# A change to a kernel

A Trainium2 kernel in raw Bass. Each change is traced through the code before it is run; then its result is given, and at the end why.

## The inputs

From the reference program:

~~~python
D_MODEL = 1024
BATCH = 1
SEQ = 256
DEPTH = 4
N_MIXERS = 3
EPS = 1e-6
SB_HEAD_DIM = 64
SB_HEADS = D_MODEL // SB_HEAD_DIM
Q_BLOCK = 128
CHUNK = 128
SG_WIDTH = D_MODEL
SG_GROUPS = 8
SG_HEAD_DIM = SG_WIDTH // SG_GROUPS
SSM_GROUP = 16
SSM_GROUPS = D_MODEL // SSM_GROUP
SSM_STATE = 64
DT_MIN = 1e-3
DT_MAX = 1e-1
D_FF = 2816
CONV_K = 3
N_A = (DEPTH + 2) // 3
N_B = (DEPTH + 1) // 3
N_C = DEPTH // 3
DEPTH_2 = 1
HEAD_DIM = 64
ROPE_DIM = HEAD_DIM // 4
ROPE_THETA = 500000.0
NORM_EPS = 1e-6
ATTN_SCALE = HEAD_DIM ** -0.5
NSA_HEADS = 8
NSA_GROUPS = 2
NSA_REP = NSA_HEADS // NSA_GROUPS
CMP_LEN = 32
CMP_STRIDE = 16
CMP_HIDDEN = 256
SEL_BLOCK = 64
SEL_TOPN = 8
WINDOW = 512
WIN_QBLOCK = 128
NSA_QCHUNK = 64
MOBA_HEADS = 8
MOBA_BLOCK = 256
MOBA_TOPK = 3
MOBA_QCHUNK = 16
PAD_MULT = 256
D_FF_2 = ((-(-8 * D_MODEL // 3)) + 255) // 256 * 256
PLE_DIM = 256
IN_COLS = sum(IN_SPLITS)
IN_CUTS = tuple(int(c) for c in np.cumsum(IN_SPLITS)[:-1])
def setup_inputs(seed=0):
    out = dict(first_inputs(seed))
    for name, value in second_inputs(seed + 1).items():
        if name != "x":
            out[name + "_2"] = value
    return out
def setup_inputs(seed=0):
    import zlib
    import numpy as np
    out = dict(_drawn_inputs(seed))
    spreads = {}
    factors = {'sg_norm_g': 2.926,
     'ssm_lam_re': 8.0,
     'ssm_log_dt': 2.749,
     'ssm_b_re': 3.601,
     'ssm_b_im': 3.583,
     'ssm_c_re': 3.63,
     'ssm_c_im': 3.501,
     'ffn_conv_b': 4.392,
     'nsa_q_gain_2': 6.33,
     'nsa_kc_gain_2': 8.0,
     'nsa_ks_gain_2': 8.0,
     'nsa_kw_gain_2': 8.0,
     'nsa_pe_k_2': 8.0,
     'nsa_pe_v_2': 3.957,
     'moba_q_gain_2': 6.347,
     'moba_k_gain_2': 7.138,
     'g_ple_2': 3.645}
    for name, (base, spread) in spreads.items():
        noise = np.random.default_rng([zlib.crc32(name.encode()), seed]).standard_normal(out[name].shape)
        drawn = base * np.exp(spread * noise) if base else spread * noise
        out[name] = __import__('jax').numpy.asarray(drawn.astype(out[name].dtype))
    for name, factor in factors.items():
        out[name] = (out[name] * factor).astype(out[name].dtype)
    return out
~~~

## The kernel

This version passes the check below. Parts that the changes do not touch are left out, as marked.

~~~python
from contextlib import ExitStack
import numpy as np
import concourse.bass as bass
from concourse import mybir
ALU = mybir.AluOpType
ACT_F = mybir.ActivationFunctionType
AX = mybir.AxisListType
F32 = mybir.dt.float32
F32R = mybir.dt.float32r
I32 = mybir.dt.int32
P = 128
T = 256
# ... lines 13 to 18 left out
NRAW = 4
NHL = 3
# ... lines 21 to 57 left out
class Signals:
    def __init__(self):
        self.handle, self.count, self.value, self.final = {}, {}, {}, False
    def up(self, name, *key, by=1):
        of = SEMAPHORE.get(name, name)
        n = self.count.get(of, 0) + by
        self.count[of] = n
        assert self.value.get((name, key), n if self.final else None) == (n if self.final else None), (name, key)
        self.value[name, key] = n
        return self.handle.get(of), by
    def on(self, name, *key):
        return SEMAPHORE.get(name, name), self.value[name, key] if self.final else 0
    def settle(self, handles):
        self.handle, self.count, self.final = handles, {}, True
class Nop:
    def then_inc(self, sem, by):
        return self
# ... lines 75 to 78 left out
    def wait_ge(self, name, value):
        if self.e is not None and self.seen.get(name, 0) < value:
            self.seen[name] = value
            self.e.wait_ge(self.sig.handle[name], value)
# ... lines 83 to 86 left out
    def activation(self, *a, **k):
        return NOP if self.e is None else self.e.activation(*a, **k)
    def preload_act_table_set(self, *a, **k):
        return NOP if self.e is None else self.e.preload_act_table_set(*a, **k)
    def tensor_tensor(self, *a, **k):
        return NOP if self.e is None else self.e.tensor_tensor(*a, **k)
# ... lines 93 to 112 left out
    def dma_start(self, *a, **k):
        return NOP if self.e is None else self.e.dma_start(*a, **k)
# ... lines 115 to 126 left out
def weight_plan(A):
    plan = []
    def tile(key, src, k, n):
        plan.append((key, src, k, n))
# ... lines 131 to 142 left out
        up, dn = (A["ffn_w_up"][l], A["ffn_w_down"][l]) if l < 4 else (A["w_ffn_in_2"][0], A["w_ffn_out_2"][0])
# ... lines 144 to 146 left out
                    tile(("up", l, s, blk), rows(up, 0, 8, s * DFF + blk * 256, s * DFF + (blk + 1) * 256), 8, 256)
# ... lines 148 to 181 left out
    def ple():
        tile(("pp",), rows(A["w_ple_proj_2"][0], 0, 2, 0, D), 2, D)
        for c in range(4):
            tile(("pg", c), rows(A["w_ple_gate_2"][0], 0, 8, c * 256, (c + 1) * 256), 8, 256)
    stick("stick0", 0), ffn(0), gating(), ffn(1), s5(), ffn(2), stick("stick1", 1), ffn(3), second(), ffn(4), ple()
# ... lines 187 to 189 left out
class Net:
    def __init__(self, nc, A, out, stack):
        self.nc, self.A, self.out = nc, A, out
        self.sig = Signals()
        self.up, self.on = self.sig.up, self.sig.on
        def sb(name, shape, dt=F32):
            return stack.enter_context(nc.sbuf_tensor(name, shape, dt))
        self.raw = [sb(f"raw{i}", [P, 2048]) for i in range(NRAW)]
        self.whi = [sb(f"whi{i}", [P, 2048], F32R) for i in range(NHL)]
        self.wlo = [sb(f"wlo{i}", [P, 2048], F32R) for i in range(NHL)]
        self.x = sb("xres", [P, 2, D])
        self.xh = sb("xh", [P, KT, T], F32R)
        self.xl = sb("xl", [P, KT, T], F32R)
        self.oh = sb("oh", [P, KT, T], F32R)
        self.ol = sb("ol", [P, KT, T], F32R)
        self.ar = sb("arena", [P, 10240])
        self.ar2 = sb("arena2", [P, 9216])
        self.ident = sb("ident", [P, P])
        self.ntri = sb("ntri", [P, P])
        self.nones = sb("nones", [P, P])
        self.gt = sb("gt", [P, 112])
        self.cv = sb("cv", [P, 704])
        self.sm = sb("sm", [P, 640])
        self.p2 = sb("p2", [P, 512])
        self.hpi = sb("hpi", [P, 1])
        self.mhalf = sb("mhalf", [P, 64])
        self.B = [stack.enter_context(nc.psum_tensor(f"ps{i}", [P, 512], F32)) for i in range(8)]
        self.tabs = nc.dram_tensor("tabs", [8, P, 2048], F32, kind="Internal").ap()
        self.tabv = self.tabs.rearrange("j p (q c t) -> j p q c t", q=4, c=2)
        self.smalls, self.sm_used = {}, 0
        self.plan = weight_plan(A)
        self.index = {key: i for i, (key, _, _, _) in enumerate(self.plan)}
        self.jk = carve(self.ar, 8192, 2, D)
        self.cst = carve(self.ar2, 8192, 7, P)
        self.wsS = carve(self.ar2, 7168, 8, P)
        self.wsT = carve(self.ar2, 6144, 8, P)
    def small(self, name, n):
        if name not in self.smalls:
            self.smalls[name] = self.sm[:, self.sm_used:self.sm_used + n]
            self.sm_used += n
            assert self.sm_used <= 640
        return self.smalls[name]
    def gcol(self, i):
        return self.gt[:, i:i + 1]
    def loads(self, sp):
        for i, (key, src, k, n) in enumerate(self.plan):
# ... lines 236 to 242 stand in the diff
        last = min(self.index[key] + ahead, len(self.plan) - 1)
# ... lines 244 to 249 stand in the diff
            ac.activation(self.whi[i % NHL][:, 0:k * n], self.raw[i % NRAW][:, 0:k * n], ACT_F.Copy).then_inc(*self.up("hi", i))
            self.hi_done += 1
    def cut_lo(self, dv, key, ahead=NHL - 1):
        last = min(self.index[key] + ahead, len(self.plan) - 1)
        while self.lo_done <= last:
# ... lines 255 to 260 stand in the diff
            self.lo_done += 1
    def tile(self, pe, *key):
        i = self.index[key]
# ... lines 264 to 270 stand in the diff
        pe.matmul(o, ah, bh, start=first, stop=False)
        pe.matmul(o, ah, bl, start=False, stop=False)
        return pe.matmul(o, al, bh, start=False, stop=last)
    def feat_major(self, pe, w, m, nk, o, ah, al, k0=0, xl_of=None, ol_of=None):
# ... lines 275 to 280 stand in the diff
                           k == 0, k == nk - 1)
        return ins
    def tok_major(self, pe, w, nk, k0, nK, ah, al, outs, n, xl_of=None):
        if xl_of is not None:
            pe.wait_ge(*self.on("xl", xl_of, k0 + nk - 1))
        for k in range(nk):
            for t in range(2):
                for j in range(len(outs[t])):
                    ts = slice(t * P, (t + 1) * P)
                    ins = self.mm3(pe, outs[t][j], ah[:, k0 + k, ts], al[:, k0 + k, ts], w[0][:, k, j * n:(j + 1) * n],
                                   w[1][:, k, j * n:(j + 1) * n], k0 + k == 0, k0 + k == nK - 1)
        return ins
    def into_residual(self, pe, w, k0, key, st, first, final):
        outs = [[self.B[4 + 2 * t + j][:, :] for j in range(2)] for t in range(2)]
        hi, lo = (self.xh, self.xl) if st == "second" else (self.oh, self.ol)
        def part(k, t, j):
            return self.mm3(pe, outs[t][j], hi[:, k0 + k, t * P:(t + 1) * P], lo[:, k0 + k, t * P:(t + 1) * P],
                            w[0][:, k, j * 512:(j + 1) * 512], w[1][:, k, j * 512:(j + 1) * 512], first and k == 0, final and k == 1)
        if final:
            for t in range(2):
                for j in range(2):
                    part(0, t, j)
                    ins = part(1, t, j)
                    if (t, j) != (1, 1):
                        ins.then_inc(*self.up("sum", st, t, j))
            ins.then_inc(*self.up("tile", *key))
            return
        for k in range(2):
            for t in range(2):
                for j in range(2):
                    ins = part(k, t, j)
        ins.then_inc(*self.up("tile", *key))
    def add_residual(self, dv, st, nxt, key):
        for t in range(2):
            for j in range(2):
                xs, b = self.x[:, t, j * 512:(j + 1) * 512], self.B[4 + 2 * t + j]
                if (t, j) == (1, 1):
                    self.rstd(dv, nxt, 0)
                    dv.wait_ge(*self.on("tile", *key))
                    dv.tensor_tensor(xs[:, 0:256], b[:, 0:256], xs[:, 0:256], ALU.add).then_inc(*self.up("x_half", nxt))
                    dv.tensor_tensor(xs[:, 256:512], b[:, 256:512], xs[:, 256:512], ALU.add).then_inc(*self.up("x_new", nxt, 1, 1))
                else:
                    dv.wait_ge(*self.on("sum", st, t, j))
                    dv.tensor_tensor(xs, b[:, :], xs, ALU.add).then_inc(*self.up("x_new", nxt, t, j))
# ... lines 325 to 349 left out
    def setup_sp(self, sp):
        xin = self.A["x"].rearrange("b (t p) d -> p (b t) d", p=P)
        for j in range(2):
            for t in range(2):
                c = slice(j * 512, (j + 1) * 512)
                sp.dma_start(self.x[:, t, c], xin[:, t, c]).then_inc(*self.up(f"x_in{t}{j}", by=16))
        pst = self.ar[:, 0:P]
        sp.dma_start(pst[0:64, :], self.A["norm_g"].rearrange("a b (k p) -> (a b k) p", p=P)).then_inc(*self.up("gains_in", by=16))
# ... lines 358 to 361 left out
    def gains_dve(self, dv):
        dv.wait_ge(*self.on("gains_turned"))
        dv.tensor_copy(self.gt[:, 0:64], self.B[0][:, 0:64]).then_inc(*self.up("gains"))
    NORM_BANKS = {"stick0": (4, 5, 0, 1, 2, 3, 6, 7), "stick1": (4, 5, 0, 1, 2, 3, 6, 7), "s5": (4, 5, 0, 1, 2, 3, 6, 7),
                  "ffn2": (0, 1, 4, 5, 6, 7, 2, 3), "ple": (4, 5, 6, 7)}
# ... lines 367 to 378 left out
    def wait_x(self, e, st, t, j, half=False):
        if st == "stick0":
# ... lines 381 to 385 left out
    def norm_act(self, ac, st, gcol, more=None):
        ss = self.small("ss" + st, 5)
        for t in range(2):
            for j in range(2):
                last = t == j == 1
                c = slice(j * 512, 768 if last else (j + 1) * 512)
# ... lines 392 to 400 left out
    def turned_act(self, ac, st, gcol):
# ... lines 402 to 405 left out
        for kt in range(KT):
            b, c = self.turned_at(st, kt)
            ac.wait_ge(*self.on("x_turned", st, kt // n))
            ac.activation(self.xh[:, kt, :], b[:, c:c + 256], ACT_F.Copy, scale=self.gcol(gcol + kt)).then_inc(*self.up("xh", st, kt))
    def rstd_dve(self, dv, st, t):
# ... lines 411 to 424 left out
        if st == "stick0":
            dv.wait_ge(*self.on("const", "ident"))
        dv.tensor_scalar(dg[:, t, :], self.ident[:, :], rs[:, t:t + 1], 32.0, ALU.mult, ALU.mult).then_inc(*self.up("scaled", st, t))
    def rstd_pool(self, po, st):
        rs = self.small("rs" + st, 6)
        for t in range(2):
            po.wait_ge(*self.on("part", st, t))
            if st == "stick0":
                po.wait_ge(*self.on("const", "mhalf"))
            po.tensor_tensor(rs[:, t:t + 1], rs[:, 2 + t:3 + t], self.mhalf[:, 0:1], ALU.pow).then_inc(*self.up("rstd", st, t))
    def turned_dve(self, dv, st, gcol):
        n = KT // len(self.norm_banks(st))
        for kt in range(KT):
            b, c = self.turned_at(st, kt)
            dv.wait_ge(*self.on("xh", st, n * (kt // n) + n - 1))
            dv.scalar_tensor_tensor(self.xl[:, kt, :], b[:, c:c + 256], self.gcol(gcol + kt), self.xh[:, kt, :].bitcast(F32),
                                    ALU.mult, ALU.subtract).then_inc(*self.up("xl", st, kt))
    def norm_pe(self, pe, st):
        banks, dg = self.norm_banks(st), self.diag(st)
        n = KT // len(banks)
        if st == "stick0":
            self.gains_pe(pe)
            pe.wait_ge(*self.on("gains"))
        for t in range(2):
            pe.wait_ge(*self.on("scaled", st, t))
            for kt in range(KT):
                b, c = self.turned_at(st, kt)
                read = self.bank_read(st, banks[kt // n]) if st != "stick0" and t == 0 else None
# ... lines 453 to 468 left out
    def ffn_pe(self, pe, l, hook=None):
        st = f"ffn{l}"
        for blk in range(NB + 2):
            if blk < NB:
                for s in range(2):
                    w = self.tile(pe, "up", l, s, blk)
# ... lines 475 to 478 left out
                    for m in range(2):
                        ins = self.feat_major(pe, w, m, 8, self.up_bank(blk, s)[:, m, :], self.xh, self.xl,
                                              xl_of=st if blk == s == m == 0 else None)
# ... lines 482 to 489 left out
    def ffn_act(self, ac, l, hook=None):
        for blk in range(NB + 2):
            if blk < NB:
                self.cut_hi(ac, ("up", l, 0, blk))
            if 1 <= blk <= NB:
# ... lines 495 to 507 left out
                ac.activation(self.oh[:, 2 * i:2 * i + 2, :], self.prod_buf(b), ACT_F.Copy).then_inc(*self.up("oh_ffn", l, b))
# ... lines 509 to 525 left out
    def ffn_dve(self, dv, l, nxt, hook=None):
        st = f"ffn{l}"
        for blk in range(NB + 2):
            if blk < NB:
                self.cut_lo(dv, ("up", l, 0, blk))
            if 1 <= blk <= NB:
# ... lines 532 to 541 left out
                dv.tensor_tensor(self.ol[:, 2 * i:2 * i + 2, :], p, self.oh[:, 2 * i:2 * i + 2, :].bitcast(F32),
                                 ALU.subtract).then_inc(*self.up("ol_ffn", l, b))
            if blk < NB:
                self.cut_lo(dv, ("up", l, 1, blk))
            if hook:
                hook(blk)
            if blk < NB and l < 4:
                c = self.conv_buf(blk)
                for sh in (1, 2):
                    for s in range(2):
                        dv.wait_ge(*(self.on("tap2", l, blk, s) if sh == 1 else self.on("tap1", l, blk, s)))
                        for m in range(2):
                            dst = c[:, 2 * s + m, sh:]
                            ins = dv.scalar_tensor_tensor(dst, self.up_bank(blk, s)[:, m, 0:256 - sh], self.conv_col(l, blk, 2 - sh, s, m), dst,
                                                          ALU.mult, ALU.add)
                        ins.then_inc(*self.up("tap1" if sh == 1 else "up_out", l, blk, s))
            if blk >= 2:
                self.cut_lo(dv, ("dn", l, blk - 2), 2 if blk < NB + 1 else 1)
# ... lines 560 to 566 left out
    def stick_pe(self, pe, st, early=None):
        qT, kT, v, (m_, _, w_) = self.stick_bufs()
        B, O = self.B, self.B[3]
        def qk(s, c):
# ... lines 571 to 573 left out
            for m in range(2):
                ins = self.feat_major(pe, w, m, 8, B[4 + c][:, m * 256:(m + 1) * 256], self.xh, self.xl,
                                      xl_of=st if s == c == m == 0 else None)
            ins.then_inc(*self.up("tile", "qk", st, s, c))
        def vals(blk, s):
# ... lines 579 to 584 left out
            ins = self.tok_major(pe, w, 4, 4 * s, 8, self.xh, self.xl, [[B[6][:, :]], [B[7][:, :]]], 512)
            ins.then_inc(*self.up("tile", "v", st, blk, s))
        def scores(h):
            r, i, z = slice(64 * (h % 2), 64 * (h % 2) + 64), h // 2, B[h % 3]
# ... lines 589 to 601 left out
        def values(h):
            r, w = slice(64 * (h % 2), 64 * (h % 2) + 64), w_[h % 3]
# ... lines 604 to 630 left out
    def stick_act(self, ac, st, early=None):
        qT, kT, v, (_, ln_, w_) = self.stick_bufs()
        B, O = self.B, self.B[3]
        def qk(s, c):
# ... lines 635 to 637 left out
            if c == 0:
                ac.activation(qT[:, 2 * s:2 * s + 2, :], bv, ACT_F.Copy, scale=0.125).then_inc(*self.up("qk_out", st, s, c))
            else:
                ac.activation(kT[:, 2 * s:2 * s + 2, :], bv, ACT_F.Copy).then_inc(*self.up("qk_out", st, s, c))
        qk(0, 0)
        qk(0, 1)
        for n in range(20):
# ... lines 645 to 650 left out
            if n >= 4 and n % 2:
                h = n - 4
                ac.wait_ge(*self.on("values", st, h))
                ac.activation(self.oh[:, h // 2, :], O[:, 0:256], ACT_F.Copy).then_inc(*self.up("oh", st, h // 2))
# ... lines 655 to 662 left out
            if n in self.V_FILL:
                blk, s = self.V_FILL[n]
                self.cut_hi(ac, ("v", st, blk, s))
                if s == 1:
                    ac.wait_ge(*self.on("tile", "v", st, blk, 1))
                    ac.activation(v[:, 0, blk * 512:(blk + 1) * 512], B[6][:, :], ACT_F.Copy).then_inc(*self.up("v_act", st, blk))
# ... lines 669 to 671 left out
    def stick_dve(self, dv, st, nxt, early=None):
        qT, kT, v, (m_, ln_, _) = self.stick_bufs()
        B, O = self.B, self.B[3]
        self.cut_lo(dv, ("qk", st, 0, 0))
        self.cut_lo(dv, ("qk", st, 0, 1))
        for n in range(20):
            if n >= 4 and n % 2:
                i = (n - 4) // 2
                dv.wait_ge(*self.on("oh", st, i))
                dv.tensor_tensor(self.ol[:, i, :], O[:, 0:256], self.oh[:, i, :].bitcast(F32), ALU.subtract).then_inc(*self.up("ol", st, i))
# ... lines 682 to 691 left out
            if n in self.QK_FILL:
                self.cut_lo(dv, ("qk", st) + self.QK_FILL[n])
            if n in self.V_FILL:
                blk, s = self.V_FILL[n]
                self.cut_lo(dv, ("v", st, blk, s))
# ... lines 697 to 699 left out
            if n in self.PROJ_FILL:
                self.cut_lo(dv, ("proj", st, self.PROJ_FILL[n]))
            if early:
                early(n)
        self.cut_lo(dv, ("proj", st, 3), 1)
# ... lines 705 to 719 left out
    def conv_rows_pool(self, po):
# ... lines 721 to 723 left out
        po.dma_start(cst[:, 0:4, :], cw[0:512, :].rearrange("(a r) p -> r a p", r=P)).then_inc(*self.up("cv_in0", by=16))
        po.dma_start(cst[0:16, 4, :], cw[512:528, :]).then_inc(*self.up("cv_in1", by=16))
        po.dma_start(cst[16:128, 4, :], cb[0:112, :]).then_inc(*self.up("cv_in2", by=16))
        po.dma_start(cst[0:64, 5, :], cb[112:176, :]).then_inc(*self.up("cv_in3", by=16))
        for i, name in enumerate(("g_mix_2", "g_ffn_2", "g_ple_2", "sg_norm_g", "ssm_d")):
            po.dma_start(cst[8 * i:8 * i + 8, 6, :], A[name].rearrange("a (k p) -> (a k) p", p=P)).then_inc(*self.up(f"g_in{i}", by=16))
        po.dma_start(cst[40:48, 6, :], A["final_norm_g"].rearrange("(k p) -> k p", p=P)).then_inc(*self.up("g_in5", by=16))
    def early_pool(self, po):
        def at(n):
            if n == 2:
                self.conv_rows_pool(po)
                po.dma_start(self.wsS, self.A["sg_w_s"][0].rearrange("g t s -> t g s")).then_inc(*self.up("ws_in", by=16))
# ... lines 736 to 740 left out
    def early_pe(self, pe):
        B, cst = self.B, self.cst
        def at(n):
            if n == 7:
                pe.wait_ge(*self.on("v_act", "stick0", 0))
                pe.wait_ge(*self.on("v_dve", "stick0", 0))
# ... lines 747 to 755 left out
            if n == 10:
                pe.wait_ge(*self.on("ws_masked"))
                pe.wait_ge(*self.on("qk_out", "stick0", 3, 1))
# ... lines 759 to 782 left out
    def bias_rows(self, sp):
        _, _, bB, _, _ = self.gating_bufs()
        sp.wait_ge(*self.on("tile", "proj", "stick0", 3))
        sp.dma_start(bB.rearrange("p a b -> p (a b)"),
                     self.A["sg_b"].rearrange("a g t -> (a g t)").partition_broadcast(P)).then_inc(*self.up("bias_in", by=16))
    def gating_pe(self, pe):
        _, vg, _, _, _ = self.gating_bufs()
        B = self.B
        for blk in range(2):
            for s in range(2):
                w = self.tile(pe, "gv", blk, s)
                ins = self.tok_major(pe, w, 4, 4 * s, 8, self.xh, self.xl, [[B[2 * blk][:, :]], [B[2 * blk + 1][:, :]]], 512,
                                     xl_of="gate" if blk == 0 else None)
                ins.then_inc(*self.up("tile", "gv", blk, s))
        for s in range(4):
# ... lines 798 to 800 left out
            for m in range(2):
                ins = self.feat_major(pe, w, m, 8, B[4 + s % 3][:, m * 256:(m + 1) * 256], self.xh, self.xl)
# ... lines 803 to 814 left out
    def gating_act(self, ac):
# ... lines 816 to 830 left out
        for g in range(8):
            ac.wait_ge(*self.on("sg_prod", g))
            ac.activation(self.oh[:, g, :], gb[g % 3], ACT_F.Copy).then_inc(*self.up("oh", "gate", g))
# ... lines 834 to 840 left out
    def gating_dve(self, dv, nxt):
        uT, vg, bB, jk, gb = self.gating_bufs()
        ss, rs = self.small("ssg", 2), self.small("rsg", 2)
        for blk in range(2):
            for s in range(2):
                self.cut_lo(dv, ("gv", blk, s))
# ... lines 847 to 851 left out
        for s in range(4):
            self.cut_lo(dv, ("gu", s))
# ... lines 854 to 857 left out
        for g in range(8):
# ... lines 859 to 870 left out
            dv.tensor_tensor(self.ol[:, g, :], gbuf, self.oh[:, g, :].bitcast(F32), ALU.subtract).then_inc(*self.up("ol", "gate", g))
            if g in (3, 5, 7):
                self.cut_lo(dv, ("proj", "gate", (g - 3) // 2))
        self.cut_lo(dv, ("proj", "gate", 3), 1)
# ... lines 875 to 886 left out
    def s5_params_pool(self, po):
        k = self.s5_views()
        row, A = k["row"], self.A
        po.dma_start(row[0], A["ssm_lam_re"].rearrange("a (q g) p -> (a q) (g p)", g=2)).then_inc(*self.up("lam0", by=16))
        po.dma_start(row[1], A["ssm_lam_im"].rearrange("a (q g) p -> (a q) (g p)", g=2)).then_inc(*self.up("lam1", by=16))
        po.dma_start(row[3][:, 0:2], A["ssm_log_dt"].rearrange("a (q g) -> (a q) g", g=2)).then_inc(*self.up("lam2", by=16))
# ... lines 893 to 901 left out
        def exp(o, z, which):
# ... lines 903 to 905 left out
            ts(t1, t1, MAGIC, None, ALU.subtract)
# ... lines 907 to 928 left out
        ts(t1, t1, MAGIC, None, ALU.subtract)
# ... lines 930 to 941 left out
        for o, u, v_, op in ((k["cre"], ar, ai, ALU.add), (k["cim"], ai, ar, ALU.subtract)):
# ... lines 943 to 947 left out
        for l in range(7):
            tt(sq, p2[:, l, :, :], p2[:, l, :, :], ALU.mult)
            tt(t1, p2[:, l, 0, :], p2[:, l, 1, :], ALU.mult)
            tt(p2[:, l + 1, 0, :], sq[:, 0, :], sq[:, 1, :], ALU.subtract)
            ts(p2[:, l + 1, 1, :], t1, 2.0, None, ALU.mult)
    def s5_tables_pool(self, po, js):
        p2 = self.s5_views()["p2"]
        m1, m2 = carve(self.ar2, 7168, 4, 2, P), carve(self.ar2, 8192, 4, 2, P)
        for j in js:
# ... lines 957 to 963 left out
            for l in range(8):
# ... lines 965 to 973 left out
                po.tensor_tensor(tb[:, :, 0, n:2 * n], u1[:, :, 0, :], u2[:, :, 1, :], ALU.subtract)
                po.tensor_tensor(tb[:, :, 1, n:2 * n], u1[:, :, 1, :], u2[:, :, 0, :], ALU.add).then_inc(*self.up("s5_table", j, l))
            po.wait_ge(*self.on("s5_table", j, 7))
            po.dma_start(self.tabv[j], tb).then_inc(*self.up(f"tab_out{j}", by=16))
# ... lines 978 to 983 left out
    def s5_io_pool(self, po):
# ... lines 985 to 989 left out
        po.dma_start(br, A["ssm_b_re"][0].rearrange("(q g) p h -> (g p) q h", g=2)).then_inc(*self.up("b_in0", by=16))
        po.dma_start(bi, A["ssm_b_im"][0].rearrange("(q g) p h -> (g p) q h", g=2)).then_inc(*self.up("b_in1", by=16))
        po.iota(self.small("s5i", 2).bitcast(I32)[:, 0:1], [[0, 1]], base=0, channel_multiplier=1).then_inc(*self.up("s5_iota"))
        po.wait_ge(*self.on("s5_bbar"))
        po.dma_start(cr, A["ssm_c_re"][0].rearrange("(j a) h p -> (a h) j p", a=8)).then_inc(*self.up("c_in0", by=16))
        po.dma_start(ci, A["ssm_c_im"][0].rearrange("(j a) h p -> (a h) j p", a=8)).then_inc(*self.up("c_in1", by=16))
    def s5_prep_pe(self, pe, l):
# ... lines 997 to 1005 left out
        def at1(blk):
            if blk in (9, 10, 11, 12):
# ... lines 1008 to 1012 left out
                for hf in range(2):
                    for jj in range(4):
                        j = 4 * hf + jj
                        if blk < 11:
                            src = ob[blk - 9][:, 4 * j:4 * j + 4, :, :].rearrange("p q g h -> p (q g h)")
                        else:
                            src = cm[blk - 11][:, j, :, :].rearrange("p g s -> p (g s)")
                        ins = pe.transpose(self.B[2 * ((blk + 1) % 2) + hf][:, jj * P:(jj + 1) * P], src, self.ident[:, :])
# ... lines 1021 to 1033 left out
    def s5_prep_dve(self, dv, l):
# ... lines 1035 to 1053 left out
        def at1(blk):
            if blk == 7:
# ... lines 1056 to 1058 left out
                for i, (u, v_, op) in enumerate(((br, bi, ALU.subtract), (bi, br, ALU.add))):
# ... lines 1060 to 1064 left out
                    for g in range(2):
                        r = slice(64 * g, 64 * g + 64)
# ... lines 1067 to 1081 left out
            if blk in (9, 10, 11, 12):
                for hf in range(2):
                    bv = self.B[2 * ((blk + 1) % 2) + hf][:, :].rearrange("p (a b) -> p a b", b=P)
                    o = slice(4 * hf, 4 * hf + 4)
# ... lines 1086 to 1104 left out
    def s5_pe(self, pe):
# ... lines 1106 to 1108 left out
        def u_slot(s):
# ... lines 1110 to 1112 left out
            for m in range(2):
                ins = self.feat_major(pe, w, m, 8, B[4 + s % 2][:, m * 256:(m + 1) * 256], self.xh, self.xl, xl_of="s5" if s + m == 0 else None)
            ins.then_inc(*self.up("tile", "su", s))
        def drive(n):
            j, qq = divmod(n, 4)
            b, r = B[qq % 2], slice(32 * qq, 32 * qq + 32)
# ... lines 1119 to 1124 left out
        def read_out(n):
            j, qq = divmod(n, 4)
            cs_ = slice(32 * qq, 32 * qq + 32)
# ... lines 1128 to 1139 left out
        def glu(hf, c, s):
# ... lines 1141 to 1145 left out
            for t in range(2):
                for k in range(4):
                    kk, tt_ = 4 * s + k, slice(t * P, (t + 1) * P)
# ... lines 1149 to 1167 left out
    def s5_act(self, ac):
        uT, rings, tabs = self.s5_bufs()
        B = self.B
        def load_tab(j):
# ... lines 1172 to 1176 left out
            ac.dma_start(tabs[j % 2], self.tabv[j]).then_inc(*self.up(f"tab_in{j % 2}", j, by=16))
        def u_slot(s):
            self.cut_hi(ac, ("su", s))
            ac.wait_ge(*self.on("tile", "su", s))
            ac.activation(uT[:, 2 * s:2 * s + 2, :], B[4 + s % 2][:, :].rearrange("p (a b) -> p a b", b=256),
                          ACT_F.Copy).then_inc(*self.up("u_out", s))
# ... lines 1183 to 1185 left out
        for n in range(36):
# ... lines 1187 to 1190 left out
            if n >= 4 and n % 4 == 3:
# ... lines 1192 to 1196 left out
                ac.activation(self.oh[:, j, :], y, ACT_F.Copy).then_inc(*self.up("oh", "s5", j))
# ... lines 1198 to 1209 left out
    def s5_pool(self, po):
        _, R, tabs = self.s5_bufs()
        for n in range(34):
# ... lines 1213 to 1224 left out
            if n < 32:
# ... lines 1226 to 1229 left out
                po.tensor_tensor(zi[:, 1, :], t1[:, 1, :], t2[:, 0, :], ALU.subtract).then_inc(*self.up("zi", n))
    def s5_dve(self, dv, nxt):
        uT, R, tabs = self.s5_bufs()
        mag, B = self.s5_views()["mag"], self.B
        self.cut_lo(dv, ("su", 0))
        for n in range(36):
            if n in (1, 2, 3):
                self.cut_lo(dv, ("su", n))
# ... lines 1238 to 1270 left out
            if n >= 4 and n % 4 == 3:
# ... lines 1272 to 1278 left out
                dv.tensor_tensor(self.ol[:, j, :], y, self.oh[:, j, :].bitcast(F32), ALU.subtract).then_inc(*self.up("ol", "s5", j))
            if n in (22, 26):
                self.cut_lo(dv, ("glu", 0, (n - 22) // 4, 0))
            if n == 33:
                self.cut_lo(dv, ("glu", 1, 0, 0))
        self.cut_lo(dv, ("glu", 1, 1, 0))
        for hf in range(2):
            self.cut_lo(dv, ("glu", hf, 1, 1))
            self.cut_lo(dv, ("glu", hf, 0, 1), 2 - hf)
# ... lines 1288 to 1312 left out
    def nsa_prep_pool(self, po):
# ... lines 1314 to 1341 left out
        for i, n in enumerate([g[0] for g in GAINS] + ["nsa_kc_gain_2"]):
            po.dma_start(GG[:, i, :], A[n].rearrange("a d -> (a d)").partition_broadcast(P)).then_inc(*self.up(f"gg_in{i}", by=16))
        for i, n in enumerate(("nsa_ck_w2_2", "nsa_cv_w2_2")):
            po.dma_start(v["W2"][:, i, :, :], A[n][0].rearrange("(k p) n -> p k n", p=P)).then_inc(*self.up(f"w2_in{i}", by=16))
        for i, n in enumerate(("nsa_pe_k_2", "nsa_pe_v_2")):
            po.dma_start(v["PST"][0:16, i, :], A[n][0].rearrange("(a l) d -> a (l d)", l=2)).then_inc(*self.up(f"pe_in{i}", by=16))
        po.dma_start(v["PS"], A["p_2"].rearrange("a b (t p) d -> p (a b t) d", p=P)).then_inc(*self.up("p_in", by=16))
        po.dma_start(v["FG"], A["final_norm_g"].partition_broadcast(P)).then_inc(*self.up("fg_in", by=16))
        pos = A["positions_2"]
        po.wait_ge(*self.on("pos_zero"))
        po.dma_start(v["pi"][:, 0:2], pos.rearrange("b (t p) -> p (b t)", p=P), allow_slow_non_contiguous=True).then_inc(*self.up("pos_in0", by=16))
        po.dma_start(v["pi"][0:15, 2:3], pos[:, 31:T:16].rearrange("b c -> c b"), allow_slow_non_contiguous=True).then_inc(*self.up("pos_in1", by=16))
# ... lines 1354 to 1375 left out
    def nsa_prep_dve(self, dv):
        v = self.nsa_views()
        def at(blk):
# ... lines 1379 to 1383 left out
            if blk == 7:
# ... lines 1385 to 1395 left out
                dv.tensor_scalar(t1, t1, MAGIC, None, ALU.subtract).then_inc(*self.up("nsa_turn", 2))
# ... lines 1397 to 1409 left out
    def final_rstd_dve(self, dv, t):
# ... lines 1411 to 1415 left out
        for o, lo, hi, j in parts:
            dv.wait_ge(*self.on("squared", st, t, j))
            dv.tensor_tensor_reduce(self.fn_junk(o), self.jk[:, t, lo:hi], v["FG2"][:, lo:hi], 1.0, 0.0, ALU.mult, ALU.add,
# ... lines 1419 to 1454 left out
    def final_norm_dve(self, dv):
        v, rs = self.nsa_views(), self.small("rsf", 12)
        self.turned_dve(dv, "second", 104)
# ... lines 1458 to 1487 left out
    def second_pe(self, pe):
        N, V, B = self.nsa_views(), self.mix_views(), self.B
        QK, QT, VV = V["QK"], V["QT"], V["VV"]
        def block(name, n=512):
            bk = self.BLOCK_BANKS[name]
            nk = 4 if n == 512 else 8
            for s in range(8 // nk):
# ... lines 1495 to 1501 left out
                ins = self.tok_major(pe, w, nk, nk * s, 8, self.xh, self.xl, [[B[bk[t]][:, 0:n]] for t in range(2)], n)
# ... lines 1503 to 1515 left out
        for m in range(2):
            ins = self.feat_major(pe, w, m, 8, B[0][:, m * 256:(m + 1) * 256], self.xh, self.xl, xl_of="second" if m == 0 else None)
# ... lines 1518 to 1565 left out
    def y_turn_pe(self, pe, V, p, bank):
        src = V["OA"].rearrange("p t h d -> p t (h d)")
# ... lines 1568 to 1578 left out
        for k in range(2):
            for t in range(2):
                kt = 2 * p + k
                ins = pe.transpose(self.B[bank][:, k * 256 + t * P:k * 256 + (t + 1) * P], src[:, t, kt * P:(kt + 1) * P], self.ident[:, :])
        ins.then_inc(*self.up("y_turned", p))
    def y_turn_act(self, ac, p, bank):
        ac.wait_ge(*self.on("y_turned", p))
        ac.activation(self.oh[:, 2 * p:2 * p + 2, :], self.B[bank][:, :].rearrange("p (a b) -> p a b", b=256),
                      ACT_F.Copy).then_inc(*self.up("oh", "y", p))
    def y_turn_dve(self, dv, p, bank):
        dv.wait_ge(*self.on("oh", "y", p))
        dv.tensor_tensor(self.ol[:, 2 * p:2 * p + 2, :], self.B[bank][:, :].rearrange("p (a b) -> p a b", b=256),
                         self.oh[:, 2 * p:2 * p + 2, :].bitcast(F32), ALU.subtract).then_inc(*self.up("ol", "y", p))
    def attend_pe(self, pe, N, V):
        B, QT, VV, side = self.B, V["QT"], V["VV"], self.B[7]
        def front(n):
            qi, ki, base, _, _, _ = self.UNITS[n]
            r, b = slice(64 * base, 64 * base + 64), B[n % 2]
# ... lines 1597 to 1639 left out
        def c_scores():
# ... lines 1641 to 1643 left out
            for g in range(2):
                r_ = slice(64 * g, 64 * g + 64)
# ... lines 1646 to 1664 left out
        for n in range(28):
            if n < 24:
                front(n)
            if n < 16:
# ... lines 1669 to 1672 left out
                ins = self.feat_major(pe, w, m, 8, B[6][:, m * 256:(m + 1) * 256], self.xh, self.xl)
# ... lines 1674 to 1693 left out
    def second_act(self, ac):
# ... lines 1695 to 1715 left out
        def qt(p):
            ac.wait_ge(*self.on("qt_turned", p))
            ac.activation(V["QT"][:, 2 * p:2 * p + 2, :], B[self.QT_OUT[p][1]][:, :].rearrange("p (a b) -> p a b", b=256),
                          ACT_F.Copy).then_inc(*self.up("qt_act", p))
        self.cut_hi(ac, ("kc",))
        ac.wait_ge(*self.on("tile", "kc"))
        ac.activation(V["kcv"], B[0][:, :].rearrange("p (a b) -> p a b", b=256), ACT_F.Copy).then_inc(*self.up("kcv"))
# ... lines 1723 to 1726 left out
        ac.activation(V["fh"][:, 0:960], self.ar2[:, 4608:5568], ACT_F.Copy).then_inc(*self.up("fh_cut"))
# ... lines 1728 to 1731 left out
        for t in range(2):
            ac.activation(V["VV"][:, t, 4:12, :], B[6 + t][:, :].rearrange("p (h d) -> p h d", d=64), ACT_F.Copy).then_inc(*self.up("vv_m", t))
# ... lines 1734 to 1757 left out
        for i in range(4):
            self.cut_hi(ac, ("mup", i))
            if i % 2:
                for s in range(2):
                    s2 = 2 * (i // 2) + s
                    ac.wait_ge(*self.on("gate_sum", s2))
                    ac.activation(self.xh[:, 2 * s2:2 * s2 + 2, :], V["GZ"][0][s2], ACT_F.Copy).then_inc(*self.up("oh", "second", s2))
# ... lines 1765 to 1768 left out
    def attend_act(self, ac, N, V):
        side = self.B[7]
        for n in range(28):
            if n < 24:
                p_, sv = V["PB"][n % 3], V["sv"][n % 6]
                ac.wait_ge(*self.on("a_nmax", n))
                for i, (lo, hi) in enumerate(((0, P), (P, 384))):
                    ins = ac.activation(p_[:, lo:hi], p_[:, lo:hi], ACT_F.Exp, scale=SCALE, bias=sv[:, i:i + 1], accum_out=sv[:, 2 + i:3 + i])
                ins.then_inc(*self.up("a_exp", n))
            if n < 16:
# ... lines 1779 to 1781 left out
                else:
                    ac.wait_ge(*self.on("tile", "gz", i))
                    ac.activation(V["GZ"][i // 4][i % 4], self.B[6][:, :].rearrange("p (a b) -> p a b", b=256),
                                  ACT_F.Copy).then_inc(*self.up("gz_out", i))
            if 2 <= n < 26 and n % 2:
# ... lines 1787 to 1790 left out
                ac.activation(V["PTB"][h % 3], self.B[2 + h % 2][:, 0:384], ACT_F.Copy).then_inc(*self.up("a_pt_act", h))
# ... lines 1792 to 1798 left out
            if n == 7:
                ac.wait_ge(*self.on("c_turned"))
                ac.activation(V["PC"], side[:, 0:256].rearrange("p (a b) -> p a b", b=P), ACT_F.Copy).then_inc(*self.up("c_pc"))
            if n in (13, 14):
                self.y_turn_act(ac, n - 11, 7)
    def rope(self, e, t1, t2, c, s, u, name, out):
# ... lines 1805 to 1809 left out
        e.tensor_tensor(t1, u[0], u[1], ALU.subtract)
# ... lines 1811 to 1838 left out
    def second_dve(self, dv, nxt):
        N, V, B = self.nsa_views(), self.mix_views(), self.B
        QK, GG = V["QK"], N["GG"]
        def cuts(name):
            for s in range(2):
                self.cut_lo(dv, (name, s))
        def heads(name, h0, n, t, gi):
            b = B[self.BLOCK_BANKS[name][t]][:, :]
            dst = QK[:, t, h0:h0 + n, :]
            sq = V["SQ"][self.SQ_USE[name, t] % 3][:, 0:n, :]
            dv.wait_ge(*self.on("head_sq", name, t))
            if name == "qn":
                ins = dv.tensor_tensor(dst.rearrange("p (r g) d -> p r g d", g=2), b.rearrange("p (g r d) -> p r g d", g=2, r=4),
                                       GG[:, gi:gi + 1, :].unsqueeze(1).to_broadcast([P, 4, 2, 64]), ALU.mult)
            elif name == "kvn":
                src = b.rearrange("p (a k h d) -> p a k h d", a=2, k=2, h=2)[:, :, 0, :, :]
                dst = dst.rearrange("p (a h) d -> p a h d", h=2)
                for i in range(2):
                    ins = dv.tensor_tensor(dst[:, i, :, :], src[:, i, :, :], GG[:, gi + i:gi + i + 1, :].to_broadcast([P, 2, 64]), ALU.mult)
            else:
                ins = dv.tensor_tensor(dst, b.rearrange("p (h d) -> p h d", d=64), GG[:, gi:gi + 1, :].to_broadcast([P, n, 64]), ALU.mult)
# ... lines 1860 to 1868 left out
        self.cut_lo(dv, ("kc",))
# ... lines 1870 to 1888 left out
        dv.tensor_tensor(V["fl"][:, 0:960], self.ar2[:, 4608:5568], V["fh"][:, 0:960].bitcast(F32), ALU.subtract).then_inc(*self.up("fl_cut"))
# ... lines 1890 to 1905 left out
        self.cut_lo(dv, ("mix",))
# ... lines 1907 to 1911 left out
        for c in range(2):
            for i in range(2):
                self.cut_lo(dv, ("cmp", c, i))
# ... lines 1915 to 1919 left out
        for i in range(4):
            br = 1 - i % 2
            self.cut_lo(dv, ("mup", i))
            for s in range(2):
# ... lines 1924 to 1928 left out
                if br == 0:
# ... lines 1930 to 1932 left out
                    dv.tensor_tensor(self.xl[:, 2 * s2:2 * s2 + 2, :], gz, self.xh[:, 2 * s2:2 * s2 + 2, :].bitcast(F32),
                                     ALU.subtract).then_inc(*self.up("ol", "second", s2))
            if i == 2:
                self.cut_lo(dv, ("proj", "second", 0))
        for i in range(1, 4):
            self.cut_lo(dv, ("proj", "second", i), 2 if i < 3 else 1)
        self.add_residual(dv, "second", nxt, ("proj", "second", 3))
    def attend_dve(self, dv, N, V):
# ... lines 1941 to 1950 left out
        for n in range(28):
            if n < 24:
# ... lines 1953 to 1956 left out
                for i, (lo, hi) in enumerate(((0, P), (P, 384))):
                    ins = dv.tensor_tensor_reduce(p_[:, lo:hi], b[:, lo:hi], cmf[:, lo:hi], 1.0, -3.0e38, ALU.add, ALU.max, sv[:, i:i + 1])
# ... lines 1959 to 1961 left out
            if n < 16 and n % 2 == 0:
                self.cut_lo(dv, ("gz", n // 2))
# ... lines 1964 to 2018 left out
            if n == 5:
# ... lines 2020 to 2026 left out
                dv.tensor_tensor(sc16, sc16, mx.unsqueeze(2).to_broadcast([P, 16, 16]), ALU.subtract).then_inc(*self.up("sc_top"))
# ... lines 2028 to 2032 left out
                r2 = rcp.rearrange("p (t h) -> p t h", t=2)
                step(dv.tensor_tensor(r2, r2, V["gt4"][:, :, :, 0], ALU.mult), 9)
                dv.tensor_tensor(sc16, sc16, rcp.unsqueeze(2).to_broadcast([P, 16, 16]), ALU.mult).then_inc(*self.up("c_prob"))
            if n in (8, 9):
                t = n - 8
                dv.wait_ge(*self.on("c_out", t))
                dv.tensor_copy(OA[:, t, 0:8, :], side[:, :].rearrange("p (a b) -> p a b", b=64)).then_inc(*self.up("cmp_out", t))
            if n in (13, 14):
                self.y_turn_dve(dv, n - 11, 7)
    def ple_bufs(self):
        return carve(self.ar, 512, 2, D), carve(self.ar, 2560, 2, D)
    def p_turn_pe(self, pe):
        ps, b = self.nsa_views()["PS"], self.B[2]
        def at(blk):
            if blk == 2:
                pe.wait_ge(*self.on("gated", 4, 1))
                pe.wait_ge(*self.on("silu", 4, 1))
                pe.wait_ge(*self.on("p_in"))
                for kk in range(2):
                    for t in range(2):
                        ins = pe.transpose(b[:, kk * 256 + t * P:kk * 256 + (t + 1) * P], ps[:, t, kk * P:(kk + 1) * P], self.ident[:, :])
                ins.then_inc(*self.up("p_turned"))
        return at
    def p_turn_act(self, ac):
        def at(blk):
            if blk == 2:
                ac.wait_ge(*self.on("p_turned"))
                ac.activation(self.oh[:, 6:8, :], self.B[2][:, :].rearrange("p (a b) -> p a b", b=256), ACT_F.Copy).then_inc(*self.up("oh", "p"))
        return at
    def p_turn_dve(self, dv):
        def at(blk):
            if blk == 2:
                dv.wait_ge(*self.on("oh", "p"))
                dv.tensor_tensor(self.ol[:, 6:8, :], self.B[2][:, :].rearrange("p (a b) -> p a b", b=256), self.oh[:, 6:8, :].bitcast(F32),
                                 ALU.subtract).then_inc(*self.up("prep_out", 4, 2))
        return at
    def ple_pe(self, pe):
        B = self.B
        w = self.tile(pe, "pp")
        outs = [[B[2 * t + j][:, :] for j in range(2)] for t in range(2)]
        self.tok_major(pe, w, 2, 0, 2, self.oh[:, 6:8, :], self.ol[:, 6:8, :], outs, 512).then_inc(*self.up("tile", "pp"))
        self.norm_pe(pe, "ple")
        for c in range(4):
# ... lines 2076 to 2082 stand in the diff
    def ple_act(self, ac):
        pj, sg = self.ple_bufs()
        B = self.B
        self.cut_hi(ac, ("pp",))
        self.norm_act(ac, "ple", 80)
        ac.wait_ge(*self.on("tile", "pp"))
        for t in range(2):
            for j in range(2):
                ac.activation(pj[:, t, j * 512:(j + 1) * 512], B[2 * t + j][:, :], ACT_F.Copy).then_inc(*self.up("pj", t, j))
        for c in range(4):
            self.cut_hi(ac, ("pg", c))
            ac.wait_ge(*self.on("tile", "pg", c))
            for t in range(2):
# ... lines 2096 to 2103 stand in the diff
            cc = slice(c * 256, (c + 1) * 256)
            for t in range(2):
                dv.wait_ge(*self.on("pg_sig", c, t))
                dv.tensor_tensor(sg[:, t, cc], sg[:, t, cc], pj[:, t, cc], ALU.mult).then_inc(*self.up("pg_prod", c, t))
                dv.wait_ge(*self.on("pg_prod", c, t))
                dv.tensor_tensor(self.x[:, t, cc], self.x[:, t, cc], sg[:, t, cc], ALU.add).then_inc(*self.up("x_out", c, t))
    def stores(self, sp):
        dst = self.out.rearrange("b (t p) d -> p (b t) d", p=P)
        for c in range(4):
            cc = slice(c * 256, (c + 1) * 256)
            for t in range(2):
                sp.wait_ge(*self.on("x_out", c, t))
                sp.dma_start(dst[:, t, cc], self.x[:, t, cc]).then_inc(*self.up("stored", c, t, by=16))
        sp.wait_ge(*self.on("stored", 3, 1))
    def sync(self, sp):
        self.setup_sp(sp)
        self.loads(sp)
        self.stores(sp)
    def gpsimd(self, po):
        self.setup_pool(po)
        self.rstd_pool(po, "stick0")
        self.stick_pool(po, "stick0", self.early_pool(po))
        self.rstd_pool(po, "ffn0")
        self.s5_params_pool(po)
        self.s5_tables_pool(po, range(0, 2))
        self.rstd_pool(po, "gate")
        self.gating_pool(po)
        self.s5_tables_pool(po, range(2, 3))
        self.rstd_pool(po, "ffn1")
        self.s5_tables_pool(po, range(3, 8))
        self.s5_io_pool(po)
        self.rstd_pool(po, "s5")
        self.s5_pool(po)
        self.rstd_pool(po, "ffn2")
        self.rstd_pool(po, "stick1")
        self.stick_pool(po, "stick1")
        self.rstd_pool(po, "ffn3")
        self.nsa_prep_pool(po)
        self.final_rstd_pool(po)
        self.second_pool(po)
        self.rstd_pool(po, "ffn4")
        self.rstd_pool(po, "ple")
    def scalar(self, ac):
        self.hi_done = 0
        ac.preload_act_table_set("natural_log_exp_and_others")
        self.norm_act(ac, "stick0", 0, more=lambda: self.cut_hi(ac, ("qk", "stick0", 0, 0), 0))
        self.stick_act(ac, "stick0")
        self.norm_act(ac, "ffn0", 8)
        self.ffn_act(ac, 0, self.s5_prep_act(ac))
        self.norm_act(ac, "gate", 16)
        self.gating_act(ac)
        self.norm_act(ac, "ffn1", 24)
        self.ffn_act(ac, 1)
        self.norm_act(ac, "s5", 32)
        self.s5_act(ac)
        self.norm_act(ac, "ffn2", 40)
        self.ffn_act(ac, 2)
        ac.preload_act_table_set("natural_log_exp_and_others")
        self.norm_act(ac, "stick1", 48)
        self.stick_act(ac, "stick1")
        self.norm_act(ac, "ffn3", 56)
        self.ffn_act(ac, 3, self.nsa_prep_act(ac))
        self.norm_act(ac, "second", 104, more=lambda: ac.wait_ge(*self.on("nsa_rot")))
        self.second_act(ac)
        self.norm_act(ac, "ffn4", 72)
        self.ffn_act(ac, 4, self.p_turn_act(ac))
        self.ple_act(ac)
# ... lines 2171 to 2178 stand in the diff
        self.turned_dve(dv, "ffn0", 8)
        self.ffn_dve(dv, 0, "gate", self.s5_prep_dve(dv, 0))
        self.turned_dve(dv, "gate", 16)
        self.gating_dve(dv, "ffn1")
        self.turned_dve(dv, "ffn1", 24)
        self.ffn_dve(dv, 1, "s5", self.s5_prep_dve(dv, 1))
        self.turned_dve(dv, "s5", 32)
        self.s5_dve(dv, "ffn2")
        self.turned_dve(dv, "ffn2", 40)
        self.ffn_dve(dv, 2, "stick1")
        self.turned_dve(dv, "stick1", 48)
        self.stick_dve(dv, "stick1", "ffn3")
        self.turned_dve(dv, "ffn3", 56)
        self.ffn_dve(dv, 3, "second", self.nsa_prep_dve(dv))
        self.final_norm_dve(dv)
        self.second_dve(dv, "ffn4")
        self.turned_dve(dv, "ffn4", 72)
        self.ffn_dve(dv, 4, "ple", self.p_turn_dve(dv))
        self.ple_dve(dv)
    def tensor(self, pe):
        self.tiles_used = 0
        self.norm_pe(pe, "stick0")
        self.stick_pe(pe, "stick0", self.early_pe(pe))
        self.norm_pe(pe, "ffn0")
        self.ffn_pe(pe, 0, self.s5_prep_pe(pe, 0))
        self.norm_pe(pe, "gate")
        self.gating_pe(pe)
        self.norm_pe(pe, "ffn1")
        self.ffn_pe(pe, 1, self.s5_prep_pe(pe, 1))
        self.norm_pe(pe, "s5")
        self.s5_pe(pe)
        self.norm_pe(pe, "ffn2")
        self.ffn_pe(pe, 2)
        self.norm_pe(pe, "stick1")
        self.stick_pe(pe, "stick1")
        self.norm_pe(pe, "ffn3")
        self.ffn_pe(pe, 3, self.nsa_prep_pe(pe))
        self.norm_pe(pe, "second")
        self.second_pe(pe)
        self.norm_pe(pe, "ffn4")
        self.ffn_pe(pe, 4, self.p_turn_pe(pe))
        self.ple_pe(pe)
PREP_BANKS = {(0, 3): 2, (1, 10): 9, (3, 5): 4, (4, 3): 2}
def program(nc, A, out):
# ... lines 2223 to 2256 left out
~~~

## The check

Each version is built for the chip and then run in the instruction-level simulator with its race detector on. The run must end, and the outputs must be finite and agree with the reference within bounds. A version can fail by a data race, a semaphore race, a deadlock, NaN or inf, wrong values, a read of memory that it has not written, or a refusal by the build. The simulator fills memory that was never written with NaN and refuses most reads of bytes that still belong to an earlier tile.

## Change 1, to the kernel above

~~~diff
--- before.py
+++ after.py
@@ -236,7 +236,11 @@
             if i >= NRAW:
                 sp.wait_ge(*self.on("lo", i - NRAW))
             dst = self.raw[i % NRAW][:, 0:k * n].rearrange("p (k n) -> p k n", k=k)
-            sp.dma_start(dst, src).then_inc(*self.up(f"raw{i % NRAW}", i, by=16))
+            if i == 0:
+                sp.dma_start(dst[:, 0:4, :], src[:, 0:4, :]).then_inc(*self.up("raw_first", by=16))
+                sp.dma_start(dst[:, 4:8, :], src[:, 4:8, :]).then_inc(*self.up("raw0", 0, by=16))
+            else:
+                sp.dma_start(dst, src).then_inc(*self.up(f"raw{i % NRAW}", i, by=16))
             if key == ("gv", 1, 1):
                 self.bias_rows(sp)
     def cut_hi(self, ac, key, ahead=NHL - 1):
@@ -244,6 +248,13 @@
         while self.hi_done <= last:
             i = self.hi_done
             _, _, k, n = self.plan[i]
+            if i == 0:
+                ac.wait_ge(*self.on("raw_first"))
+                ac.activation(self.whi[0][:, 0:1024], self.raw[0][:, 0:1024], ACT_F.Copy).then_inc(*self.up("hi_first"))
+                ac.wait_ge(*self.on("raw0", 0))
+                ac.activation(self.whi[0][:, 1024:2048], self.raw[0][:, 1024:2048], ACT_F.Copy).then_inc(*self.up("hi", 0))
+                self.hi_done = 1
+                continue
             ac.wait_ge(*self.on(f"raw{i % NRAW}", i))
             if i >= NHL:
                 ac.wait_ge(*self.on("tile", *self.plan[i - NHL][0]))
@@ -255,6 +266,11 @@
             i = self.lo_done
             _, _, k, n = self.plan[i]
             s = slice(0, k * n)
+            if i == 0:
+                dv.wait_ge(*self.on("hi_first"))
+                dv.tensor_tensor(self.wlo[0][:, 0:1024], self.raw[0][:, 0:1024], self.whi[0][:, 0:1024].bitcast(F32),
+                                 ALU.subtract).then_inc(*self.up("lo_first"))
+                s = slice(1024, 2048)
             dv.wait_ge(*self.on("hi", i))
             dv.tensor_tensor(self.wlo[i % NHL][:, s], self.raw[i % NRAW][:, s], self.whi[i % NHL][:, s].bitcast(F32),
                              ALU.subtract).then_inc(*self.up("lo", i))
@@ -264,7 +280,7 @@
         assert i == self.tiles_used, (key, self.plan[self.tiles_used][0])
         self.tiles_used += 1
         _, _, k, n = self.plan[i]
-        pe.wait_ge(*self.on("lo", i))
+        pe.wait_ge(*(self.on("lo", i) if i else self.on("lo_first")))
         return (self.whi[i % NHL][:, 0:k * n].rearrange("p (k n) -> p k n", k=k),
                 self.wlo[i % NHL][:, 0:k * n].rearrange("p (k n) -> p k n", k=k))
     def mm3(self, pe, o, ah, al, bh, bl, first, last):
@@ -275,6 +291,8 @@
         for k in range(nk):
             if xl_of is not None:
                 pe.wait_ge(*self.on("xl", xl_of, k0 + k))
+                if xl_of == "stick0" and k == 4:
+                    pe.wait_ge(*self.on("lo", 0))
             if ol_of is not None:
                 pe.wait_ge(*self.on("ol", ol_of, k0 + k))
             ins = self.mm3(pe, o, w[0][:, k, m * P:(m + 1) * P], w[1][:, k, m * P:(m + 1) * P], ah[:, k0 + k, :], al[:, k0 + k, :],
@@ -2076,7 +2094,7 @@
             w = self.tile(pe, "pg", c)
             for t in range(2):
                 for k in range(8):
-                    pe.wait_ge(*self.on("xl", "ple", 7))
+                    pe.wait_ge(*self.on("xl", "ple", max(k, 1)))
                     ins = self.mm3(pe, B[4 + c][:, t * 256:(t + 1) * 256], self.xh[:, k, t * P:(t + 1) * P], self.xl[:, k, t * P:(t + 1) * P],
                                    w[0][:, k, :], w[1][:, k, :], k == 0, k == 7)
             ins.then_inc(*self.up("tile", "pg", c))
@@ -2096,8 +2114,9 @@
                 ac.activation(sg[:, t, c * 256:(c + 1) * 256], B[4 + c][:, t * 256:(t + 1) * 256], ACT_F.Sigmoid).then_inc(*self.up("pg_sig", c, t))
     def ple_dve(self, dv):
         pj, sg = self.ple_bufs()
+        self.cut_lo(dv, ("pp",), 1)
+        self.turned_dve(dv, "ple", 80)
         self.cut_lo(dv, ("pp",))
-        self.turned_dve(dv, "ple", 80)
         dv.wait_ge(*self.on("pj", 1, 1))
         for c in range(4):
             self.cut_lo(dv, ("pg", c))
@@ -2171,8 +2190,8 @@
     def vector(self, dv):
         self.lo_done = 0
         self.rstd_dve(dv, "stick0", 0)
+        self.gains_dve(dv)
         self.rstd_dve(dv, "stick0", 1)
-        self.gains_dve(dv)
         self.cut_lo(dv, ("qk", "stick0", 0, 0), 0)
         self.turned_dve(dv, "stick0", 0)
         self.stick_dve(dv, "stick0", "ffn0", self.early_dve(dv))
~~~

### Trace

1. The hunks, in order.
 - `loads`: the DMA of weight 0 into `raw[0]` is split in two, on semaphores `raw_first` and `raw0`.
 - `cut_hi`: for i == 0, two copies into `whi[0]`, signalling `hi_first` and `hi`.
 - `cut_lo`: for i == 0, two subtractions into `wlo[0]`, signalling `lo_first` and `lo`.
 - `tile`: for index 0, PE waits on `lo_first` instead of `lo`.
 - `feat_major`: an extra wait on `lo` 0 at k == 4 when `xl_of == "stick0"`.
 - `ple_pe`: the wait on `xl` 7 becomes `xl` max(k,1).
 - `ple_dve`: `cut_lo(("pp",), 1)` goes before `turned_dve`, and the default cut after it.
 - `vector`: `gains_dve` moves between the two stick0 `rstd_dve` calls.

2. Load split. `dst` is `raw[0][:, 0:k*n]` seen as p k n. The first consumer is `cut_hi(ac, ("qk", "stick0", 0, 0), 0)`, and that tile is used with nk = 8 and two 128-column halves, so k = 8, n = 256 and k*n = 2048. Rows 0:4 are columns 0..1023 and rows 4:8 are 1024..2047, which together cover the old transfer. The `weight_plan` line for this tile is left out, but stick0 is first in the plan and the split matches its use. Each DMA increments its own semaphore by 16, so neither can satisfy the other's wait; the Trainium skill's DMA page asks for the full 16 on a semaphore per transfer in flight, and that is kept. `raw0` later rises to 32 for i = 4, which waits on `lo` 0 first.

3. Does the ACT half read bytes that have landed? It waits on `raw_first`, then reads 0:1024, then waits on `raw0` for key 0 and reads 1024:2048. Both writes stay inside their halves. `hi_done = 1` and `continue` preserve the loop count, and with ahead 0 the loop ends there. `up("hi", 0)` still gives exactly one count for tile 0, so later `hi` numbers are unchanged.

4. DVE half. `hi_first` precedes the subtraction over 0:1024. Then `s = slice(1024, 2048)`, and the original lines wait on `hi` 0 and write the second half with `lo` 0. All operands are in SBUF, of the same types as before, at aligned starts (byte 4096). Each half of `wlo[0]` is written once.

5. Can slot 0 be reused too early? For i = 4, SP waits on `lo` 0 only, while the first half of `raw[0]` is read by the `lo_first` instruction. That instruction is earlier on VectorE, whose queue is strict FIFO, and the Trainium skill says a following DVE operation does not start until the pipe empties, so its reads precede `lo` 0. The ACT reads are covered as well: DVE waited on `hi_first` and on `hi` 0. For i = 3, `whi[0]` waits on the tile-0 signal from PE, and `wlo[0]` waits on `hi` 3, which carries it. Closed.

6. PE on tile 0. `tile` waits on `lo_first`, so rows 0..3 of both parts are ready, since DVE had already waited on `hi_first`. In `qk(0, 0)`, m = 0 passes `xl_of = "stick0"`:
 - k = 0 waits on `xl` 0 and uses row 0.
 - k = 3 uses columns 768..1023.
 - k = 4 waits on `lo` 0 before row 4, and that implies `hi` 0.
 - k = 7 uses the last row.
 m = 1 has `xl_of` None, but it follows the wait in the same PE stream. For the next tile `self.on("lo", 1)` is a higher value of the same semaphore. `stick1` tiles have i nonzero and wait on their whole `lo`.

7. Names. `up` records `raw_first`, `hi_first` and `lo_first` in a counting pass and `on` returns their values in the final pass; `wait_ge` caches by semaphore name. How `handle` is filled is in left-out lines of `program`, as is the total of semaphores, so neither is guessed at.

8. `gains_dve` moved. Could it deadlock? DVE now waits for `gains_turned` before `rstd_dve` 1. PE's `norm_pe` calls `gains_pe` first, then waits on `gains`, then on `scaled` 0. The printed order thus puts nothing from rstd 1 in front of the gains transposes; their body is left out, but their input is the DMA `gains_in`. `scaled` 0 precedes the moved call on DVE. PE's first norm writes to the banks, B[0] included, still follow the `gains` wait, so the `tensor_copy` from B[0] is not overtaken. `gt` is written earlier than before, and ACT reads it after `x_turned`, which follows `gains` through PE.

9. `ple_pe` wait. The norm banks for "ple" are (4,5,6,7), so n = 2 and kt 0 and 1 share bank 4. The c = 0 products go into B[4]. Is a reader still on bank 4 when the k = 0 matmul starts? The wait is `xl` 1, not `xl` 0: DVE is finished with kt 0 and 1, and DVE's own wait on `xh` 1 shows ACT is finished too. DVE and ACT then work in banks 5..7 while PE writes bank 4. Different banks do not collide.

10. Later trips. k = 1 waits on `xl` 1, k = 2 on `xl` 2, k = 7 on `xl` 7. Each `xl` k follows `xh` k, so both stationary parts are ready. By the end of t = 0 PE has seen `xl` 7, so t = 1 and c = 1..3, which write B[5], B[6] and B[7], begin after all norm reads. In bank 4 the t = 1 group opens after t = 0 has closed, so the cleared bits of the bank harm no open sum.

11. `ple_dve` order. `cut_lo(("pp",), 1)` makes `lo` for pg 0; the one for pp is already made in `ffn_dve`. PE's pp tile, in front of `norm_pe`, needs only pp. ACT's `cut_hi(("pp",))` brings `hi` up to pg 1 before its norm, with waits on tiles three back, none later than the final ffn tile. `turned_dve` needs `xh`, which needs PE's norm, which needs pp's `lo`, already issued. PE's pg 0 finds its `lo` before the turned work. pg 1 is cut after it; no printed wait needed for `xl` requires pg 1's `lo`. On the load side, raw for pg 3 waits on the `lo` four back, the last ffn tile; that too is earlier. No cycle appears.

12. Weighing. The riskiest new access is PE's write of B[4] while the ple norm is still being read, and `max(k, 1)` together with the two-tiles-per-bank layout closes it. The second is the early read of weight rows 0..3, closed by `lo_first` and by the k == 4 wait on `lo` 0. The only open points are unseen semaphore bookkeeping and the unseen gains body, with no printed line against them. The forecast is that the version passes.

Verdict before the run: it passes the check (chance of passing: 90 in 100).

### Result

The version passed the check. It also gave the right result on a Trainium2 chip.

## Why change 1 passed

A near version failed with a data race:

~~~text
PsumBankConflict: PSUM bank conflict (core 0): PE WRITE(ps4) and the earlier DVE READ(ps4) both use PSUM bank 4, partitions 0-31, and nothing orders them: the earlier instruction is DVE instruction #1651 and engine PE is only synchronized with DVE instructions through #1650.
[cut]
~~~

From that version to this one:

~~~diff
--- before.py
+++ after.py
@@ -2095,5 +2095,5 @@
             for t in range(2):
                 for k in range(8):
-                    pe.wait_ge(*self.on("xl", "ple", 7 if t else k))
+                    pe.wait_ge(*self.on("xl", "ple", max(k, 1)))
                     ins = self.mm3(pe, B[4 + c][:, t * 256:(t + 1) * 256], self.xh[:, k, t * P:(t + 1) * P], self.xl[:, k, t * P:(t + 1) * P],
                                    w[0][:, k, :], w[1][:, k, :], k == 0, k == 7)
~~~

The likeliest place to break was bank 4 in `ple_pe`. For "ple" the norm banks are `(4, 5, 6, 7)`, so `n = KT // len(banks)` gives n = 2, and turned tiles 0 and 1 share `ps4`. The products for c = 0 go to `B[4 + c]`, the same bank, and the very first matmul writes its columns 0 to 255.

With the near version's `7 if t else k`, that matmul waits for `xl` 0 only. DVE still has the `scalar_tensor_tensor` of kt = 1 to run, and it reads the other half of bank 4. The message says that PE is synchronized with DVE through #1650 and that the unordered reader is #1651; these are likely the kt = 0 and kt = 1 reads.

`max(k, 1)` makes the first matmul wait for `xl` 1. DVE issues that read only after `xh` 1, so ACT has also finished with bank 4. After that the norm reads of DVE and ACT are in banks 5 to 7. At t = 0 the k loop reaches `xl` 7, and program order on PE carries this to t = 1 and to c = 1 to 3.

The deciding rule comes from the PSUM page and the message: two engines must not touch one bank and quadrant unordered, even at different columns. The version passed the check and gave the right result on a chip; the near version on a chip is not run.

The trace in hindsight. Step 9 decided it, with the right cause: two turned tiles per bank, hence `xl` 1. Its clause that ACT then works in banks 5..7 holds for the norm reads only: after them `ple_act` copies `B[2 * t + j]`, banks 0 to 3, which PE does not write after the pp tile. False, step 6: under m = 0, "k = 3 uses columns 768..1023"; the slice `m * P:(m + 1) * P` gives 768..895. False, step 11: "raw for pg 3 waits on the `lo` four back, the last ffn tile"; the plan runs pp, pg 0 to pg 3, so four back is pp. Its `lo` is issued before the turned work, so no cycle follows.

Step 5 quoted the DVE drain without the page's qualification that an instruction not held starts earlier. Step 2's separate semaphores rest on the unprinted `SEMAPHORE` map. The pass settles, for the simulator, the doubts of steps 7 and 8 about handles and the gains body.

To carry over. When a wait before a matmul is loosened to an earlier tile's signal, count how many tiles share the PSUM bank that the matmul overwrites, and wait for the last reader of that bank, not only for the operand.
